# A change to a kernel

A Trainium2 kernel in raw Bass for eight cores. Each change is traced through the code before it is run; then its result is given, and at the end why.

## The inputs

From the reference program:

~~~python
D_MODEL = 1024
BATCH = 2
SEQ = 8192
DEPTH = 1
GRID_W = 64
CTX_LEN = 256
HEAD_DIM = 64
N_Q_HEADS = 8
N_KV_HEADS = 2
GQA_GROUP = N_Q_HEADS // N_KV_HEADS
WINDOW = 128
BLOCK = 128
ROPE_BASE = 10000.0
ROPE_PAIRS = HEAD_DIM // 4
N_GMLP_GROUPS = 8
GMLP_GROUP_DIM = 64
GMLP_WIDTH = N_GMLP_GROUPS * GMLP_GROUP_DIM
CHUNK = 128
FFN_HIDDEN = ((8 * D_MODEL // 3 + 255) // 256) * 256
Q_W = N_Q_HEADS * HEAD_DIM
KV_W = N_KV_HEADS * HEAD_DIM
IN_SPLITS = (Q_W, Q_W + KV_W, Q_W + 2 * KV_W, Q_W + 2 * KV_W + GMLP_WIDTH,
             Q_W + 2 * KV_W + 2 * GMLP_WIDTH, Q_W + 2 * KV_W + 2 * GMLP_WIDTH + D_MODEL)
IN_W = Q_W + 2 * KV_W + 2 * GMLP_WIDTH + 2 * D_MODEL
LN_EPS = 1e-5
NEG_INF = -1e30
DEEPNORM_ALPHA = (2 * DEPTH) ** 0.25
DEEPNORM_BETA = (8 * DEPTH) ** -0.25
kernel_name = 'hybrid_window_gqa_gmlp_dit_block'
def setup_inputs(seed: int = 0) -> dict:
    key = jax.random.key(seed)
    ks = jax.random.split(key, 21)
    f32 = jnp.float32
    def nrm(k, shape, s):
        return jax.random.normal(k, shape, f32) * s
    return {
        'x': nrm(ks[0], (BATCH, SEQ, D_MODEL), 1.0),
        'c': nrm(ks[1], (BATCH, D_MODEL), 1.0),
        'ctx': nrm(ks[2], (BATCH, CTX_LEN, D_MODEL), 1.0),
        'c_ctx': nrm(ks[3], (D_MODEL,), 1.0),
        'w_ada': nrm(ks[4], (DEPTH, D_MODEL, 6 * D_MODEL), 0.5 * D_MODEL ** -0.5),
        'b_ada': nrm(ks[5], (DEPTH, 6 * D_MODEL), 0.02),
        'w_in': nrm(ks[6], (DEPTH, D_MODEL, IN_W), D_MODEL ** -0.5),
        'attn_sink': nrm(ks[7], (DEPTH, N_Q_HEADS), 0.5),
        'gmlp_ln_g': 1.0 + nrm(ks[8], (DEPTH, GMLP_WIDTH), 0.02),
        'gmlp_ln_b': nrm(ks[9], (DEPTH, GMLP_WIDTH), 0.02),
        'w_spatial': nrm(ks[10], (DEPTH, N_GMLP_GROUPS, CHUNK, CHUNK), CHUNK ** -0.5),
        'b_spatial': 1.0 + nrm(ks[11], (DEPTH, N_GMLP_GROUPS, CHUNK), 0.02),
        'w_branch_a': nrm(ks[12], (DEPTH, Q_W, D_MODEL), Q_W ** -0.5),
        'w_branch_b': nrm(ks[13], (DEPTH, GMLP_WIDTH, D_MODEL), GMLP_WIDTH ** -0.5),
        'w_out': nrm(ks[14], (DEPTH, D_MODEL, D_MODEL), DEEPNORM_BETA * D_MODEL ** -0.5),
        'ln1_g': 1.0 + nrm(ks[15], (DEPTH, D_MODEL), 0.02),
        'ln1_b': nrm(ks[16], (DEPTH, D_MODEL), 0.02),
        'w_ffn_in': nrm(ks[17], (DEPTH, D_MODEL, 2 * FFN_HIDDEN), D_MODEL ** -0.5),
        'w_ffn_out': nrm(ks[18], (DEPTH, FFN_HIDDEN, D_MODEL), DEEPNORM_BETA * FFN_HIDDEN ** -0.5),
        'ln2_g': 1.0 + nrm(ks[19], (DEPTH, D_MODEL), 0.02),
        'ln2_b': nrm(ks[20], (DEPTH, D_MODEL), 0.02),
    }
~~~

## The kernel

This version passes the check below. Parts that the changes do not touch are left out, as marked.

~~~python
import numpy as np
from contextlib import ExitStack
import concourse.bass as bass
import concourse.mybir as mybir
from concourse.bass_utils import run_bass_kernel_spmd
F32 = mybir.dt.float32
BF16 = mybir.dt.bfloat16
AF = mybir.ActivationFunctionType
ALU = mybir.AluOpType
NCORES = 8
D = 1024
T = 2048
NT = 16
TH = 2304
NTH = 18
CTX = 256
# ... lines 17 to 27 left out
class Op:
    __slots__ = ('id', 'eng', 'fn', 'deps', 'dur', 'lat', 'prio', 'dma', 'bytes', 'succ', 'npred', 'ready', 'pos',
                 'need', 'vc', 'vdma', 'sem', 'semval', 'tick', 'est', 'last')
class Rec:
    def __init__(self):
        self.calls = []
    def __getattr__(self, name):
        def f(*a, **kw):
            self.calls.append((name, a, kw))
            return self
        return f
# ... lines 39 to 45 stand in the diff
        self.ops = []
        self.cells = {}
    @staticmethod
    def is_ap(x):
        return hasattr(x, 'ap') and hasattr(x, 'offset') and hasattr(x, 'tensor')
    def cells_of(self, ap):
# ... lines 52 to 55 left out
        if name not in ('arena', 'psum'):
            n = 1 + sum(s * (k - 1) for s, k in dims)
            return [(name, i) for i in range(off // (128 * D), (off + n - 1) // (128 * D) + 1)]
# ... lines 59 to 76 left out
    def free(ap):
        n = 1
        for s, k in list(ap.ap)[1:]:
            n *= int(k)
        return n
    def cost(self, eng, name, a, kw, out, ins):
# ... lines 83 to 92 left out
            return 0.2 + max(n, self.free(ins[0])) / 985.0
        if eng == 'dve':
            if name == 'bn_stats':
                return 0.155 + self.free(ins[0]) / 960.0
# ... lines 97 to 103 stand in the diff
                return 0.1 + n / 1200.0
            if name == 'tensor_tensor':
                if kw.get('op') == ALU.pow:
                    return 0.56
# ... lines 108 to 111 left out
    def packets(eng, src, dst):
        total = 1
        for _, k in dst.ap:
            total *= int(k)
        run = 1
        for st, k in reversed([(int(a), int(b)) for a, b in dst.ap][1:]):
# ... lines 118 to 120 left out
        esz = 4 if (src if eng == 'pool' else dst).dtype == F32 else 2
# ... lines 122 to 126 left out
    def op(self, eng, fn, dur=None, prio=None, after=(), order=()):
# ... lines 128 to 130 left out
        o.id = len(self.ops)
# ... lines 132 to 138 left out
        for name, a, kw in rec.calls:
# ... lines 140 to 155 left out
        o.dur = total if dur is None else dur
# ... lines 157 to 199 left out
    def schedule(self):
# ... lines 201 to 213 left out
        order = {e: [] for e in self.ENG}
# ... lines 215 to 300 left out
        self.order = order
        self.est = max(free.values())
    def emit(self, nc, es):
        self.schedule()
        ops, order = self.ops, self.order
# ... lines 306 to 323 left out
        for o in seq:
# ... lines 325 to 342 left out
            if o.dma:
                bits[o.id] = ndma
                for k, last in enumerate(sem_last):
# ... lines 346 to 350 left out
                else:
                    o.sem = len(sem_last)
                    o.semval = 16
                    sem_last.append(o)
# ... lines 355 to 387 left out
def build_nc(debug_stop=None):
    nc = bass.Bass("TRN2", target_bir_lowering=False)
    es = ExitStack()
    G = Graph()
    def din(name, shape):
        return nc.dram_tensor(name, list(shape), F32, kind="ExternalInput").ap()
    xh = din("xh", [TH, D])
    ctxb = din("ctxb", [CTX, D])
    cvec_d = din("cvec", [128, 16])
    wada_d = din("wada", [24, 128, 8 * 256])
    badac_d = din("badac", [128, 128])
    badabc_d = din("badabc", [128, 2048])
    wqk_d = din("wqk", [5, 128, 8 * 128])
    wu_d = din("wu", [4, 128, 8 * 128])
    wv_d = din("wv", [128, 8 * 128])
    wvb_d = din("wvb", [128, 8 * 512])
    wc1_d = din("wc1", [8, 128, 24 * 128])
    wout_d = din("wout", [128, 8 * 1024])
    wst_d = din("wst", [128, 8 * 128])
    bsbc_d = din("bsbc", [128, 512])
    wff1_d = din("wff1", [NR, 128, 8 * 512])
    wff2_d = din("wff2", [NR, 128, FG * 1024])
    ropec_d = din("ropec", [128, TH])
    ropes_d = din("ropes", [128, TH])
    masks_d = din("masks", [128, 4 * 128])
    ident_d = din("ident", [128, 128])
    perm_d = din("perm", [128, 128])
    esink_d = din("esink", [128, 8])
    glgc_d = din("glgc", [128, 8])
# ... lines 417 to 421 left out
    arena = es.enter_context(nc.sbuf_tensor("arena", [128, ARENA_BYTES // 2], BF16))
    psum = es.enter_context(nc.psum_tensor("psum", [128, 4096], F32))
    def at(kib, dtype, *shape):
        off = int(kib * KB)
        esz = 4 if dtype == F32 else 2
        n = int(np.prod(shape))
        assert off % 32 == 0 and off + n * esz <= ARENA_BYTES, (off, n * esz)
        a = arena[:, off // 2: off // 2 + n * esz // 2]
        if dtype == F32:
            a = a.bitcast(F32)
        if len(shape) == 2:
            a = a.rearrange('p (a b) -> p a b', a=shape[0])
        elif len(shape) == 3:
            a = a.rearrange('p (a b c) -> p a b c', a=shape[0], b=shape[1])
        elif len(shape) == 4:
            a = a.rearrange('p (a b c d) -> p a b c d', a=shape[0], b=shape[1], c=shape[2])
        return a
    def bk(i, n=1):
        return psum[:, i * 512:(i + n) * 512]
    def bkb(i):
        return psum[:, i * 512:(i + 1) * 512].bitcast(BF16)
    def flat(a):
        return a.rearrange('p a b -> p (a b)') if len(a.shape) == 3 else a
    cst = [0]
    def const(dtype, *shape):
        esz = 4 if dtype == F32 else 2
        off = cst[0]
        cst[0] += (int(np.prod(shape)) * esz + 31) // 32 * 32
        return at(off / KB, dtype, *shape)
    ident = const(BF16, 128)
    perm = const(BF16, 128)
    masks = const(BF16, 4, 128)
    esink = const(F32, 8)
# ... lines 455 to 458 left out
    sc = const(BF16, 16)
    glgc = const(F32, 8)
    bias2 = const(F32, 4, 128)
    g2bc = const(F32, 1024)
    neghalf = const(F32, 8)
    NST = 12
    stt = const(F32, NST, 16)
    mvr = const(F32, NST, 8)
# ... lines 467 to 473 stand in the diff
    merged = [at(94, BF16, 8, 8, 128), at(126, BF16, 8, 8, 128)]
    kT = at(120, BF16, TH)
    kcT = at(124.5, BF16, CTX)
    vaug = at(125, BF16, NTH, 2, 66)
    vcaug = at(129.75, BF16, 2, 2, 66)
    vnp = [at(102, BF16, 8, 512), at(131, BF16, 8, 512)]
# ... lines 480 to 489 stand in the diff
    wu = at(154, BF16, 4, 8, 128)
    wvb = at(162, BF16, 8, 512)
    hcT = at(170, BF16, 8, CTX)
    ropec = at(174, F32, TH)
    ropes = at(183, F32, TH)
    qraw = [at(192 + i, BF16, 512) for i in range(2)]
    rt = [at(194 + 4 * i, F32, 2, 512) for i in range(2)]
    g1bc = at(202, F32, 1024)
    bslice = [at(206, F32, 256), at(148, F32, 256)]
    wada1b = [at(88, BF16, 8, 256), at(194, BF16, 8, 256)]
    scb = at(170, BF16, 8, 128)
    PT = [at(78, BF16, 5, 8, 128), at(110, BF16, 5, 8, 128)]
    sbt = [at(166, F32, 512), at(172, F32, 512)]
    yatm = [at(168 + i, BF16, 512) for i in range(2)]
    wc1 = [at(x, BF16, 24, 128) for x in (154, 160, 142, 182, 188)]
    th = [at(150, F32, 2, 512), at(174, F32, 2, 512), at(178, F32, 2, 512)]
    woutb = at(182, BF16, 8, 1024)
    wstage = at(198, F32, 1024)
    xr2 = [at(46, F32, D), at(62, F32, D)]
    ln1g = at(50, F32, D)
    ln1b = at(66, F32, D)
    xnb2 = [at(166 + 2 * i, BF16, D) for i in range(2)]
    w1 = [at(198, BF16, 8, 512), at(142, BF16, 8, 512), at(158, BF16, 8, 512)]
    w2 = [at(x, BF16, FG, 1024) for x in (54, 58, 70, 74, 46)]
    w2st = [at(170, F32, 512), at(180, F32, 512)]
    sgb = [at(172 + 2 * i, F32, 512) for i in range(2)]
    actb = [at(x, BF16, FG, 1024) for x in (176, 150, 154, 50, 62, 66)]
    y0 = [at(182 + 4 * i, F32, D) for i in range(2)]
# ... lines 518 to 527 stand in the diff
            def f(e, i0=i0):
                for i in range(i0, min(i0 + part, n)):
                    r = e.matmul(out, lhsT=pairs[i][0], rhs=pairs[i][1], start=(i == 0), stop=(i == n - 1))
                return r
            o = G.op('pe', f)
        return o
    st_i = [0]
    def stats(src, n, both=False):
        s = st_i[0] % NST
        st_i[0] += 1
        st, mv = stt[:, s], mvr[:, s]
        for i in range(n // 512):
# ... lines 540 to 552 stand in the diff
        def __call__(self):
            self.i += 1
            return self.b[(self.i - 1) % len(self.b)]
    def col_block(h, w, bank):
        kind, q = {0: 0, 1: 1, 3: 2, 4: 3}[h // 4], h % 4
        pm = bk(bank)[:, 0:4]
        def f(e):
            for s in range(2):
                for k in range(8):
                    r = e.matmul(pm[:, 2 * s:2 * s + 2], lhsT=w[:, k, s * 128:(s + 1) * 128], rhs=sc[:, k:16:8],
                                 start=(k == 0), stop=(k == 7))
            return r
        G.op('pe', f, dur=16 * 0.055)
        dst, ba = modc[:, kind, q, 0:4], badac[:, kind, q, 0:4]
        if kind in (1, 3):
            G.op('dve', lambda e: e.scalar_tensor_tensor(out=dst, in0=pm, scalar=1.0, in1=ba, op0=ALU.add, op1=ALU.add))
        else:
            G.op('dve', lambda e: e.tensor_tensor(out=dst, in0=pm, in1=ba, op=ALU.add))
    def bc_block(h, w, bank):
        which, q = (0, h - 8) if h < 12 else (1, h - 20)
        gi = which * 4 + q
        pb = bk(bank)[:, 0:256]
        bsl = bslice[h % 2]
        load(bsl, badabc_d[:, gi * 256:(gi + 1) * 256])
        mm(pb, [(scb[:, k, :], w[:, k, :]) for k in range(8)])
        dst = (g2bc if which else g1bc)[:, q * 256:(q + 1) * 256]
        G.op('dve', lambda e: e.tensor_tensor(out=dst, in0=pb, in1=bsl, op=ALU.add))
        if which == 0:
            G.op('dve', lambda e: e.tensor_scalar(out=dst, in0=dst, scalar1=0.5, scalar2=None, op0=ALU.mult))
    def mcol(kind, chunk, which):
# ... lines 583 to 610 stand in the diff
                    out=dst, in_=pt, func=AF.Identity, scale=sc_, bias=sh_))
            else:
                G.op('dve', lambda e, pt=pt, dst=dst, sc_=sc_, sh_=sh_: e.tensor_scalar(
                    out=dst, in0=pt, scalar1=sc_, scalar2=sh_, op0=ALU.mult, op1=ALU.add))
    qk_i = [0]
    def qk_unit(m, hcol, n, dst, banks, pbanks):
        pq, ps = bk(banks())[:, 0:n], bk(pbanks())[:, 0:n]
        r = qk_i[0] % 2
        qk_i[0] += 1
        mm(pq, [(wqk[:, m, k, :], hT[:, k, hcol:hcol + n]) for k in range(8)])
        qr = qraw[r][:, 0:n]
        a, b_ = rt[r][:, 0, 0:n], rt[r][:, 1, 0:n]
        G.op('act', lambda e: e.activation(out=qr, in_=pq, func=AF.Copy))
        G.op('pe', lambda e: e.matmul(ps, lhsT=perm, rhs=qr, start=True, stop=True))
        G.op('dve', lambda e: e.tensor_tensor(out=a, in0=pq, in1=ropec[:, hcol:hcol + n], op=ALU.mult))
        G.op('dve', lambda e: e.tensor_tensor(out=b_, in0=ps, in1=ropes[:, hcol:hcol + n], op=ALU.mult))
        G.op('pool', lambda e: e.tensor_tensor(out=dst, in0=a, in1=b_, op=ALU.add))
    def k_unit(g, banks, pbanks=None):
# ... lines 629 to 635 stand in the diff
        dst = (vaug if kind == 'x' else vcaug)[:, ti, :, 0:64]
        pv = bk(banks())[:, 0:128]
        mm(pv, [(src[:, k, ti * 128:(ti + 1) * 128], wv[:, k, :]) for k in range(8)], 8)
        G.op('act', lambda e: e.activation(out=dst, in_=pv.rearrange('p (a b) -> p a b', a=2), func=AF.Copy))
    def kc_unit(banks):
        pq = bk(banks())[:, 0:CTX]
        mm(pq, [(wqk[:, 4, k, :], hcT[:, k, :]) for k in range(8)])
        G.op('act', lambda e: e.activation(out=kcT, in_=pq, func=AF.Copy))
# ... lines 644 to 667 stand in the diff
            ks = srcs[s][0]
            def f(e, b0=b0, ks=ks):
                for kv in range(2):
                    i = e.matmul(bk(b0 + kv), lhsT=ks[kv * 64:(kv + 1) * 64, :], rhs=qT[kv * 64:(kv + 1) * 64, g, :, tt],
                                 start=True, stop=True)
                return i
            G.op('pe', f, dur=0.23)
            G.op('act', lambda e, s=s, b0=b0: e.activation(out=flat(P[:, s]), in_=bk(b0, 2), func=AF.Exp, scale=0.125),
                 after=gelus[-1:])
            if s in (0, 2):
                mi = (0 if j == 0 else 1) if s == 0 else (3 if j == NT - 1 else 2)
                G.op('dve', lambda e, s=s, mi=mi: e.tensor_tensor(
                    out=P[:, s], in0=P[:, s], in1=masks[:, mi:mi + 1, :].to_broadcast([128, 8, 128]), op=ALU.mult))
        pf = bk(bk_misc())
        def f(e):
            for c in range(4):
                for gi in range(2):
                    i = e.matmul(pf[gi * 64:(gi + 1) * 64, c * 128:(c + 1) * 128],
                                 lhsT=vn(j)[:, (2 * c + gi) * 64:(2 * c + gi + 1) * 64], rhs=wst[:, 2 * c + gi, :],
                                 start=True, stop=True)
            return i
        G.op('pe', f, dur=0.25)
        sb = sbt[j % 2]
        for c in range(4):
            G.op('dve', lambda e, c=c: e.scalar_tensor_tensor(
                out=sb[:, c * 128:(c + 1) * 128], in0=pf[:, c * 128:(c + 1) * 128], scalar=glgc[:, c:c + 1],
                in1=bias2[:, c, :], op0=ALU.mult, op1=ALU.add))
        G.op('dve', lambda e: e.tensor_tensor(out=ybT[:, g, :, tt], in0=sb.rearrange('p (a b) -> p a b', a=4),
                                              in1=guT[:, g, :, tt], op=ALU.mult))
        ya = yatm[j % 2]
        ob = bk(4).rearrange('p (g d) -> p g d', g=4)
        for kv in range(2):
            def f(e, kv=kv):
                for h in range(4):
                    for s in range(5):
                        i = e.matmul(ob[:, h, 0:65], lhsT=P[:, s, kv * 4 + h, :], rhs=srcs[s][1][:, kv, 0:65],
                                     start=(s == 0), stop=(s == 4))
                return i
            G.op('pe', f, dur=20 * 0.038)
            dn = dens[:, j % 2, kv]
            G.op('dve', lambda e, kv=kv, dn=dn: e.tensor_tensor(out=dn[:, 0:4], in0=ob[:, :, 64], in1=esk[:, 4 * kv:4 * kv + 4],
                                                                op=ALU.add))
            G.op('dve', lambda e, dn=dn: e.reciprocal(out=dn[:, 4:8], in_=dn[:, 0:4]))
            G.op('dve', lambda e, kv=kv, dn=dn: e.tensor_tensor(
                out=ya[:, kv * 256:(kv + 1) * 256].rearrange('p (g d) -> p g d', g=4), in0=ob[:, :, 0:64],
                in1=dn[:, 4:8].unsqueeze(2).to_broadcast([128, 4, 64]), op=ALU.mult))
        pt = bkb(bk_misc())
        def f(e):
            for c in range(4):
                i = e.transpose(pt[:, c * 128:(c + 1) * 128], ya[:, c * 128:(c + 1) * 128], ident)
            return i
        G.op('pe', f, dur=0.25)
        G.op('dve', lambda e: e.tensor_copy(out=yaT[:, g, :, tt], in_=pt[:, 0:512].rearrange('p (a b) -> p a b', a=4)))
# ... lines 721 to 723 left out
    def c1_load(i):
        cast_load(flat(c1_slot(i)), wc1_d[i % 8])
    def c1_unit(i, g, banks):
        w = c1_slot(i)
# ... lines 728 to 734 stand in the diff
            G.op('act', lambda e, x=x, pg=pg: e.activation(out=t2[:, x], in_=pg, func=AF.Tanh, scale=0.5))
        for x, y in enumerate((yaT, ybT)):
            pa = bk(banks())
            mm(pa, [(w[:, 4 * x + k, :], y[:, g, k, :]) for k in range(4)])
            G.op('dve', lambda e, x=x, pa=pa: e.scalar_tensor_tensor(out=t2[:, x], in0=t2[:, x], scalar=1.0, in1=pa,
                                                                     op0=ALU.add, op1=ALU.mult))
        dst = merged[g // 2][:, 4 * (g % 2):4 * (g % 2) + 4, m, :]
        G.op('pool', lambda e: e.tensor_tensor(
            out=dst, in0=t2[:, 0].rearrange('p (a b) -> p a b', a=4),
            in1=t2[:, 1].rearrange('p (a b) -> p a b', a=4), op=ALU.add))
    def wout_step(k):
        load(wstage, wout_d[:, k * 1024:(k + 1) * 1024])
# ... lines 747 to 753 stand in the diff
            hs = slice(half * 512, (half + 1) * 512)
            mm(pm, [(merged[t // 8][:, t % 8, k, :], woutb[:, k, hs]) for k in range(8)])
            G.op('dve', lambda e, pm=pm, hs=hs: e.scalar_tensor_tensor(out=w[:, hs], in0=x[:, hs], scalar=ALPHA, in1=pm,
                                                                       op0=ALU.mult, op1=ALU.add))
        rstd, nmr = stats(w, 1024, True)
        G.op('act', lambda e: e.activation(out=w, in_=w, func=AF.Identity, scale=rstd, bias=nmr))
        G.op('pool', lambda e: e.tensor_tensor(out=w, in0=w, in1=ln1g, op=ALU.mult))
        G.op('pool', lambda e: e.tensor_tensor(out=w, in0=w, in1=ln1b, op=ALU.add))
        rstd2, nmr2 = stats(w, 1024, True)
# ... lines 763 to 766 left out
        for h in range(2):
            def f(e, h=h):
                pt = bkb(tb[h]).rearrange('p (c t q) -> p c t q', c=4, t=2)
                for c in range(4):
                    r = e.transpose(pt[:, c, p], xn[:, (4 * h + c) * 128:(4 * h + c + 1) * 128], ident)
                return r
            G.op('pe', f, dur=4 * 0.058)
        if p:
            for c in range(8):
                pt = bkb(tb[c // 4])[:, (c % 4) * 256:(c % 4 + 1) * 256]
                G.op('act', lambda e, c=c, pt=pt: e.activation(
                    out=h2T[:, c, (t - 1) * 128:(t + 1) * 128], in_=pt, func=AF.Identity,
                    scale=mcol(3, c, 0), bias=mcol(2, c, 0)))
    def load_w1(i):
        cast_load(flat(w1[i % 3]), wff1_d[i % NR])
    w2st_i = [0]
    def load_w2(i):
        for q in range(2 * FG):
            stg = w2st[w2st_i[0] % 2]
            w2st_i[0] += 1
            fi, hs = q // 2, slice((q % 2) * 512, (q % 2 + 1) * 512)
# ... lines 788 to 818 left out
    G.finals = []
    held = []
    def tail(t, b0):
# ... lines 822 to 825 left out
        st, mv = stt[:, s], mvr[:, s]
# ... lines 827 to 829 left out
        if t == NT - 1:
# ... lines 831 to 836 left out
            for h in range(2):
                G.op('dve', lambda e, h=h: e.scalar_tensor_tensor(
                    out=bk(b0 + h), in0=bk(b0 + h), scalar=mv[:, 0:1], in1=ln2g[:, half(h)], op0=ALU.subtract,
                    op1=ALU.mult))
            held[0]()
            for h in range(2):
                G.op('dve', lambda e, h=h: e.scalar_tensor_tensor(
                    out=acc[:, half(h)], in0=bk(b0 + h), scalar=rs, in1=ln2b[:, half(h)], op0=ALU.mult,
                    op1=ALU.add))
                G.finals.append(load(out_d[t * 128:(t + 1) * 128, half(h)], acc[:, half(h)]))
            return
        for h in range(2):
            G.op('dve', lambda e, h=h: e.scalar_tensor_tensor(
                out=bk(b0 + h), in0=bk(b0 + h), scalar=1.0, in1=acc[:, half(h)], op0=ALU.mult, op1=ALU.add,
                accum_out=st[:, h:h + 1]))
        G.op('dve', lambda e: e.tensor_scalar(out=mv[:, 0:1], in0=st[:, 0:1], scalar1=st[:, 1:2], scalar2=-1.0 / D,
                                              op0=ALU.add, op1=ALU.mult))
        G.op('act', lambda e: e.activation(out=junk, in_=bk(b0, 2), func=AF.Square, bias=mv[:, 0:1], scale=1.0,
                                           accum_out=st[:, 8:9]))
        yy = bk(b0, 2) if t == NT - 2 else y
        G.op('dve', lambda e: e.scalar_tensor_tensor(out=yy, in0=bk(b0, 2), scalar=mv[:, 0:1], in1=ln2g, op0=ALU.add,
                                                     op1=ALU.mult))
        G.op('dve', lambda e: e.tensor_scalar(out=rs, in0=st[:, 8:9], scalar1=1.0 / D, scalar2=EPS, op0=ALU.mult,
                                              op1=ALU.add))
        G.op('pool', lambda e: e.tensor_tensor(out=rs, in0=rs, in1=neghalf[:, 0:1], op=ALU.pow))
        def close():
            if t == NT - 2:
                G.op('dve', lambda e: e.scalar_tensor_tensor(out=acc, in0=yy, scalar=rs, in1=ln2b, op0=ALU.mult,
                                                             op1=ALU.add))
            else:
                G.op('act', lambda e: e.activation(out=acc, in_=y, func=AF.Copy, scale=rs))
                G.op('pool', lambda e: e.tensor_tensor(out=acc, in0=acc, in1=ln2b, op=ALU.add))
            G.finals.append(load(out_d[t * 128:(t + 1) * 128, :], acc))
        if t == NT - 2:
            held.append(close)
        else:
# ... lines 873 to 950 stand in the diff
            i = e.matmul(pr[(g % 2) * 64:(g % 2 + 1) * 64, (g // 2) * 128:(g // 2 + 1) * 128], lhsT=ones, rhs=wst[:, g, :],
                         start=True, stop=True)
        return i
    G.op('pe', f)
    for c in range(4):
        G.op('dve', lambda e, c=c: e.scalar_tensor_tensor(
            out=bias2[:, c, :], in0=pr[:, c * 128:(c + 1) * 128], scalar=glgc[:, 4 + c:5 + c], in1=bias2[:, c, :],
            op0=ALU.mult, op1=ALU.add))
    G.op('act', lambda e: e.activation(out=esk, in_=esink, func=AF.Exp), after=gelus[-1:])
    B67 = Banks(6, 7)
    k_unit(2, B67, bk_misc)
# ... lines 962 to 972 stand in the diff
                if vs:
                    v_unit(vs.pop(0), B67)
    c1_load(0)
    c1_load(1)
    for f in fill:
        f()
    for i in range(2, 5):
        c1_load(i)
    c1 = [(m, 0) for m in range(4)]
    for m in range(8):
# ... lines 983 to 989 stand in the diff
        if g == 1 and m < 3:
            c1_load(m + 5)
        if g == 1 and m >= 5:
            c1_load(m + 3)
        if g == 1 and m == 4:
            for k in range(8):
                wout_step(k)
# ... lines 997 to 1004 stand in the diff
    B0126 = Banks(0, 1, 2, 6)
    for m in range(8):
        c2(m, B34)
# ... lines 1008 to 1013 left out
    B4 = Banks(4)
# ... lines 1015 to 1019 left out
    for half in range(2):
        base = half * NR
        sets = [(0, 1), (2, 3), (4, 5), (6, 7), (8, 9, 10)] if half == 0 else [(0, 1), (2, 3), (4, 5), (6, 7, 8, 9, 10)]
        seq.append((half, [tuple(base + r for r in s) for s in sets]))
    GUB = Banks(0, 1, 6)
# ... lines 1025 to 1038 left out
        todo.append([u for i in s for u in gu_round(i)])
# ... lines 1040 to 1050 left out
    for n, s in enumerate(allsets):
        half = s[0] // NR
        fill = list(todo[n + 1]) if n + 1 < len(todo) else []
        per = -(-len(fill) // 8)
# ... lines 1055 to 1058 left out
        for q in range(8):
            t = 8 * half + q
            tick()
            if n == len(allsets) - 1:
                b0 = (2, 4, 0, 6)[q % 4]
            else:
                b0 = 2 if n < 2 or dn_i[0] % 2 == 0 else 4
            dn(s, t, b0, lastset)
            dn_i[0] += 1
            lo, hi = q * per, (q + 1) * per
            if n == len(allsets) - 2:
                lo, hi = q * 3 // 2, (q + 1) * 3 // 2 if q < 7 else len(fill)
            if n < 3 and q == 6:
                hi = lo
            elif n < 3 and q == 7:
                lo -= per
            for u in fill[lo:hi]:
# ... lines 1076 to 1082 left out
        if n == 1:
            load(ln2g, ln2g_d)
            load(ln2b, ln2b_d)
    G.emit(nc, es)
    es.close()
# ... lines 1088 to 1094 stand in the diff
    C = np.zeros((64, TH), np.float64)
    Sg = np.zeros((64, TH), np.float64)
    for d in range(64):
        p_ = rows if d < 32 else cols
# ... lines 1099 to 1101 left out
        C[d] = np.cos(ang)
        Sg[d] = -np.sin(ang) if dd < 16 else np.sin(ang)
    C = C.astype(np.float32)
    Sg = Sg.astype(np.float32)
    return np.concatenate([C, C], 0), np.concatenate([Sg, Sg], 0)
def _perm_matrix():
    P = np.zeros((128, 128), np.float32)
# ... lines 1109 to 1114 left out
def prep_inputs(inp):
    f = lambda a: np.ascontiguousarray(np.asarray(a, dtype=np.float32))
# ... lines 1117 to 1124 left out
    def ktile(w):
        n = w.shape[1]
        return np.ascontiguousarray(w.reshape(8, 128, n).transpose(1, 0, 2)).reshape(128, 8 * n)
# ... lines 1128 to 1133 left out
    wqk = pieces(w_in[:, qkcols])
    wu = pieces(w_in[:, 768:1280])
    wv = ktile(w_in[:, 640:768])
    wvb = ktile(w_in[:, 1280:1792])
# ... lines 1138 to 1148 left out
    wst = np.ascontiguousarray(w_s.transpose(2, 0, 1)).reshape(128, 8 * 128)
# ... lines 1150 to 1154 left out
    glgc = np.ascontiguousarray(np.concatenate([glg.reshape(4, 128).T, glb.reshape(4, 128).T], 1))
    badac = np.zeros((128, 4, 4, 8), np.float32)
    for kind, off in enumerate((0, 1024, 3072, 4096)):
        col = b_ada[off:off + 1024].reshape(4, 2, 128).transpose(2, 0, 1)
        for which in range(2):
            badac[:, kind, :, which:4:2] = col
    badac = badac.reshape(128, 128)
    badabc = np.ascontiguousarray(np.broadcast_to(
        np.concatenate([b_ada[2048:3072], b_ada[5120:6144]])[None, :], (128, 2048)))
    wff1 = np.zeros((NR, 128, 8, 512), np.float32)
    wff2 = np.zeros((NR, 128, FG, 1024), np.float32)
# ... lines 1166 to 1174 left out
    ident = np.eye(128, dtype=np.float32)
    perm = _perm_matrix()
    ki = np.arange(128)[:, None]
    qi = np.arange(128)[None, :]
    maskP = (ki >= qi).astype(np.float32)
    maskN = (ki <= qi).astype(np.float32)
    zero = np.zeros((128, 128), np.float32)
    bc = lambda v: np.ascontiguousarray(np.broadcast_to(v[None, :], (128, v.shape[0])))
    shared = dict(wada=wada_t, badac=badac, badabc=badabc, wqk=wqk, wu=wu, wv=wv, wvb=wvb, wc1=wc1, wout=wout_t,
                  wst=wst, bsbc=bsbc, wff1=wff1, wff2=wff2, ident=ident, perm=perm, esink=bc(sink),
                  glgc=glgc, ln1g=bc(ln1g), ln1b=bc(ln1b), ln2g=bc(ln2g), ln2b=bc(ln2b))
    in_maps = []
    for core in range(NCORES):
        b = core // 4
        seg = core % 4
        start = seg * T
        xhalo = np.zeros((TH, D), np.float32)
# ... lines 1192 to 1197 stand in the diff
        rc, rs = _rope_tables(start)
        mk = np.stack([zero if seg == 0 else maskP, maskP, maskN, zero if seg == 3 else maskN], 1).reshape(128, 512)
        m = dict(shared)
        m.update(xh=xhalo, ctxb=np.ascontiguousarray(ctx[b]), cvec=cv, ropec=rc, ropes=rs, masks=np.ascontiguousarray(mk))
        in_maps.append(m)
    return in_maps
_NC_CACHE = {}
def kernel(**inputs):
# ... lines 1206 to 1209 left out
    res = run_bass_kernel_spmd(nc, in_maps, core_ids=list(range(NCORES)))
    out = np.zeros((2, SEQ, D), np.float32)
    for core in range(NCORES):
        b = core // 4
        seg = core % 4
        out[b, seg * T:(seg + 1) * T] = res.results[core]["out"]
    return out
~~~

## The check

Each version is built for the chip and then run in the instruction-level simulator with its race detector on. The run must end, and the outputs must be finite and agree with the reference within bounds. A version can fail by a data race, a semaphore race, a deadlock, NaN or inf, wrong values, a read of memory that it has not written, or a refusal by the build. The simulator fills memory that was never written with NaN and refuses most reads of bytes that still belong to an earlier tile.

## Change 1, to the kernel above

~~~diff
--- before.py
+++ after.py
@@ -39,7 +39,7 @@
 class Graph:
     ENG = ('pe', 'act', 'dve', 'pool', 'sp')
     ENGINES = 16.0
-    MARGIN = 1.0
+    MARGIN = 2.0
     PEMARGIN = 0.2
     XMARGIN = 0.15
     def __init__(self):
@@ -97,7 +97,7 @@
             fast = half_in and out.dtype == BF16 and name in ('tensor_tensor', 'tensor_copy')
             fast |= name == 'tensor_scalar' and not ps_in
             if name == 'scalar_tensor_tensor' and not ps_in and not half_in:
-                return 0.2 + n / 455.0
+                return 0.2 + n / 960.0
             return (0.2 if name == 'scalar_tensor_tensor' else 0.155) + n / (1920.0 if fast else 960.0)
         if eng == 'pool':
             if name == 'memset':
@@ -467,7 +467,7 @@
     dens = const(F32, 2, 2, 8)
     assert cst[0] <= 10 * KB, cst[0]
     hT = at(10, BF16, 8, TH)
-    h2T = hT[:, :, 128:128 + T]
+    h2T = hT[:, :, 0:T]
     qT = yaT = at(46, BF16, 4, 4, 512)
     guT = ybT = at(62, BF16, 4, 4, 512)
     xmid = [at(78 + 4 * t, F32, D) for t in range(NT)]
@@ -480,10 +480,11 @@
     wst = at(139, BF16, 8, 128)
     ones = at(141, BF16, 64)
     wada0 = [at(46 + 4 * i, BF16, 8, 256) for i in range(8)]
-    NXR = 4
-    xr = [at(78 + 4 * i, F32, D) for i in range(NXR)]
-    wada1 = [at(94 + 4 * i, BF16, 8, 256) for i in range(2)]
-    xnb = [at(110 + 2 * i, BF16, D) for i in range(2)]
+    xr = [at(x, F32, D) for x in (78, 82, 86, 90, 102, 106, 131, 135)]
+    def xslot(n):
+        return xr[n if n < 8 else n % 4]
+    wada1 = [at(98, BF16, 8, 256), at(88, BF16, 8, 256)]
+    xnb = [at(x, BF16, D) for x in (110, 112, 94, 96)]
     gvb = [at(114 + 2 * i, F32, 512) for i in range(3)]
     wqk = at(142, BF16, 5, 8, 128)
     wv = at(152, BF16, 8, 128)
@@ -518,10 +519,22 @@
     junk = at(190, F32, D)
     ln2b = at(166, F32, D)
     ln2g = at(194, F32, D)
-    def load(dst, src, **kw):
-        return G.op('sp', lambda e: e.dma_start(out=dst, in_=src), **kw)
-    def cast_load(dst, src, **kw):
-        return G.op('pool', lambda e: e.dma_start(out=dst, in_=src, max_dma_last_dim=4096), **kw)
+    spq = []
+    def load(dst, src, queued=False, **kw):
+        if queued and spq:
+            kw['order'] = spq[-1:]
+        o = G.op('sp', lambda e: e.dma_start(out=dst, in_=src), **kw)
+        if queued:
+            spq.append(o)
+        return o
+    fifo = []
+    def cast_load(dst, src, queued=False, **kw):
+        if queued and fifo:
+            kw['order'] = list(kw.get('order', ())) + fifo[-1:]
+        o = G.op('pool', lambda e: e.dma_start(out=dst, in_=src, max_dma_last_dim=4096), **kw)
+        if queued:
+            fifo.append(o)
+        return o
     def mm(out, pairs, part=4):
         n = len(pairs)
         for i0 in range(0, n, part):
@@ -540,13 +553,12 @@
             G.op('dve', lambda e, i=i: e.bn_stats(out=st[:, 6 * i:6 * i + 6], in_=src[:, 512 * i:512 * i + 512]))
         G.op('dve', lambda e: e.bn_aggr(out=mv[:, 0:2], in_=st[:, 0:6 * (n // 512)]))
         G.op('dve', lambda e: e.tensor_scalar(out=mv[:, 2:3], in0=mv[:, 1:2], scalar1=EPS, scalar2=None, op0=ALU.add))
-        G.op('dve', lambda e: e.tensor_scalar(out=mv[:, 5:6], in0=mv[:, 0:1], scalar1=-1.0, scalar2=None, op0=ALU.mult))
         G.op('pool', lambda e: e.tensor_tensor(out=mv[:, 3:4], in0=mv[:, 2:3], in1=neghalf[:, 0:1], op=ALU.pow))
         if both:
-            G.op('pool', lambda e: e.tensor_scalar(out=mv[:, 4:5], in0=mv[:, 5:6], scalar1=mv[:, 3:4], scalar2=1.0,
+            G.op('pool', lambda e: e.tensor_scalar(out=mv[:, 4:5], in0=mv[:, 0:1], scalar1=mv[:, 3:4], scalar2=-1.0,
                                                    op0=ALU.mult, op1=ALU.mult))
             return mv[:, 3:4], mv[:, 4:5]
-        return mv[:, 3:4], mv[:, 5:6]
+        return mv[:, 3:4], mv[:, 0:1]
     class Banks:
         def __init__(self, *b):
             self.b, self.i = b, 0
@@ -583,28 +595,34 @@
         i = (chunk % 2) * 2 + which
         return modc[:, kind, chunk // 2, i:i + 1]
     tiles = [('x', i) for i in range(NTH)] + [('c', i) for i in range(2)]
-    def a1_pair(i, b0, split, after=(), loads=True):
-        which = 0 if tiles[2 * i][0] == 'x' else 1
-        for p in range(2):
-            n = 2 * i + p
-            kind, ti = tiles[n]
-            src, dst = xr[n % NXR], xnb[n % 2]
-            if loads:
-                load(src, (ctxb if which else xh)[ti * 128:(ti + 1) * 128, :], after=after)
-            rstd, neg = stats(src, 1024)
-            G.op('pool', lambda e, src=src, dst=dst, rstd=rstd, neg=neg: e.tensor_scalar(
-                out=dst, in0=src, scalar1=neg, scalar2=rstd, op0=ALU.add, op1=ALU.mult))
-            for h in range(2):
-                def f(e, h=h, dst=dst, p=p):
-                    pt = bkb(b0 + h).rearrange('p (c t q) -> p c t q', c=4, t=2)
-                    for c in range(4):
-                        r = e.transpose(pt[:, c, p], dst[:, (4 * h + c) * 128:(4 * h + c + 1) * 128], ident)
-                    return r
-                G.op('pe', f, dur=4 * 0.058)
-        ti = tiles[2 * i][1]
+    def x_load(n, **kw):
+        kind, ti = tiles[n]
+        src = (ctxb if kind == 'c' else xh)[ti * 128:(ti + 1) * 128, :]
+        if 4 <= n < 8:
+            return cast_load(xslot(n), src, queued=True, **kw)
+        return load(xslot(n), src, queued=True, **kw)
+    nx = [0]
+    def a1(first, n, banks, split=False):
+        kind, ti = tiles[first]
+        which = 0 if kind == 'x' else 1
+        w = 128 * n
+        xs = []
+        for i in range(n):
+            src, dst = xslot(first + i), xnb[nx[0] % 4]
+            nx[0] += 1
+            rstd, mu = stats(src, 1024)
+            G.op('pool', lambda e, src=src, dst=dst, rstd=rstd, mu=mu: e.tensor_scalar(
+                out=dst, in0=src, scalar1=mu, scalar2=rstd, op0=ALU.subtract, op1=ALU.mult))
+            xs.append(dst)
         for c in range(8):
-            pt = bkb(b0 + c // 4)[:, (c % 4) * 256:(c % 4 + 1) * 256]
-            dst = (hcT if which else hT)[:, c, ti * 128:(ti + 2) * 128]
+            pt = bk(banks())[:, 0:w]
+            def f(e, c=c, pt=pt):
+                for i in range(n):
+                    r = e.matmul(pt[:, i * 128:(i + 1) * 128], lhsT=xs[i][:, c * 128:(c + 1) * 128], rhs=ident,
+                                 start=True, stop=True)
+                return r
+            G.op('pe', f, dur=n * 0.058)
+            dst = (hcT if which else hT)[:, c, ti * 128:ti * 128 + w]
             sc_, sh_ = mcol(1, c, which), mcol(0, c, which)
             if c % 2 == 0 or not split:
                 G.op('act', lambda e, pt=pt, dst=dst, sc_=sc_, sh_=sh_: e.activation(
@@ -629,7 +647,7 @@
         n = 512 if g < 4 else 256
         qk_unit(4, g * 512, n, kT[:, g * 512:g * 512 + n], banks, pbanks or banks)
     def q_unit(m, g, banks, pbanks=None):
-        qk_unit(m, 128 + g * 512, 512, qT[:, g, m, :], banks, pbanks or banks)
+        qk_unit(m, g * 512, 512, qT[:, g, m, :], banks, pbanks or banks)
     def v_unit(n, banks):
         kind, ti = tiles[n]
         src = hT if kind == 'x' else hcT
@@ -644,24 +662,25 @@
     gelus = []
     def u_unit(m, g, banks):
         pq = bk(banks())
-        mm(pq, [(wu[:, m, k, :], hT[:, k, 128 + g * 512:128 + (g + 1) * 512]) for k in range(8)])
+        mm(pq, [(wu[:, m, k, :], hT[:, k, g * 512:(g + 1) * 512]) for k in range(8)])
         gelus.append(G.op('act', lambda e: e.activation(out=guT[:, g, m, :], in_=pq, func=AF.Gelu_apprx_tanh)))
     def vn(t):
         return vnp[t // 8][:, t % 8]
     def vb_unit(t, banks):
         pq = bk(banks())
-        mm(pq, [(hT[:, k, (t + 1) * 128:(t + 2) * 128], wvb[:, k, :]) for k in range(8)])
+        mm(pq, [(hT[:, k, t * 128:(t + 1) * 128], wvb[:, k, :]) for k in range(8)])
         gv = gvb[t % 3]
         gelus.append(G.op('act', lambda e: e.activation(out=gv, in_=pq, func=AF.Gelu_apprx_tanh)))
-        rstd, neg = stats(gv, 512)
-        G.op('pool', lambda e: e.tensor_scalar(out=vn(t), in0=gv, scalar1=neg, scalar2=rstd, op0=ALU.add, op1=ALU.mult))
+        rstd, mu = stats(gv, 512)
+        G.op('pool', lambda e: e.tensor_scalar(out=vn(t), in0=gv, scalar1=mu, scalar2=rstd, op0=ALU.subtract, op1=ALU.mult))
     att_i = [0]
     bk_qk = Banks(0, 2)
     bk_misc = Banks(5)
     def att(j):
         g, tt = j // 4, slice((j % 4) * 128, (j % 4 + 1) * 128)
         P = PT[j % 2]
-        srcs = [(kT[:, (j + s) * 128:(j + s + 1) * 128], vaug[:, j + s]) for s in range(3)]
+        where = [j - 1 if j else NT, j, j + 1 if j < NT - 1 else NT + 1]
+        srcs = [(kT[:, p * 128:(p + 1) * 128], vaug[:, p]) for p in where]
         srcs += [(kcT[:, s * 128:(s + 1) * 128], vcaug[:, s]) for s in range(2)]
         for s in (0, 2, 1, 3, 4):
             b0 = bk_qk()
@@ -728,7 +747,7 @@
         m = i % 8
         t2 = th[c1_i[0] % 3]
         c1_i[0] += 1
-        ht = slice(128 + g * 512, 128 + (g + 1) * 512)
+        ht = slice(g * 512, (g + 1) * 512)
         for x in range(2):
             pg = bk(banks())
             mm(pg, [(w[:, 8 + 8 * x + k, :], hT[:, k, ht]) for k in range(8)])
@@ -747,7 +766,7 @@
         G.op('pool', lambda e: e.tensor_tensor(out=woutb[:, k, :], in0=wstage, in1=g1bc, op=ALU.mult))
     def c2(t, banks):
         x = xr2[t % 2]
-        load(x, xh[(t + 1) * 128:(t + 2) * 128, :])
+        load(x, xh[t * 128:(t + 1) * 128, :])
         w = xmid[t]
         for half in range(2):
             pm = bk(banks())
@@ -873,78 +892,121 @@
             close()
     load(cvec, cvec_d)
     load(flat(badac.rearrange('p a b c -> p a (b c)')), badac_d)
+    for n in range(4):
+        x_load(n)
     G.op('pool', lambda e: e.memset(neghalf, -0.5))
-    cast_load(ident, ident_d)
-    cast_load(perm, perm_d)
     G.op('act', lambda e: e.activation(out=sc, in_=cvec, func=AF.Silu))
-    for i, h in enumerate((0, 4, 1, 5, 2, 6, 3, 7)):
-        wl = cast_load(flat(wada0[i]), wada_d[h])
-        col_block(h, wada0[i], i % 2)
-    for m in (4, 0, 1, 2, 3):
-        lq = cast_load(flat(wqk[:, m]), wqk_d[m])
-    for m in range(4):
-        lu = cast_load(flat(wu[:, m]), wu_d[m])
+    first = (0, 4, 1, 5, 2, 6, 3, 7)
+    def first_load(i):
+        return cast_load(flat(wada0[i]), wada_d[first[i]], queued=True)
+    first_load(0)
+    cast_load(ident, ident_d, queued=True)
+    for i in range(1, 6):
+        first_load(i)
+    cast_load(flat(wu[:, 0]), wu_d[0], queued=True)
+    cast_load(flat(wu[:, 1]), wu_d[1], queued=True)
+    first_load(6)
+    l0 = first_load(7)
+    cast_load(flat(wu[:, 2]), wu_d[2], queued=True)
+    cast_load(flat(wu[:, 3]), wu_d[3], queued=True)
+    cast_load(flat(wqk[:, 4]), wqk_d[4], queued=True)
+    cast_load(perm, perm_d, queued=True)
     def rope_load(a, b, after):
-        load(ropec[:, a:b], ropec_d[:, a:b], after=after)
-        load(ropes[:, a:b], ropes_d[:, a:b], after=after)
-    def x_load(n):
-        return cast_load(xr[n % NXR], xh[n * 128:(n + 1) * 128, :], order=[lu])
-    a1_pair(0, 2, True)
-    a1_pair(1, 4, True)
-    a1_pair(2, 6, True)
-    rope_load(0, 640, [lq])
-    lx = [x_load(n) for n in range(6, 10)]
-    rope_load(640, 1152, [lu])
-    lw = cast_load(flat(wv), wv_d, order=lx)
-    lv = cast_load(flat(wvb), wvb_d, order=[lw])
-    cast_load(flat(masks), masks_d, order=[lv])
-    lw = cast_load(flat(wst), wst_d, order=[lv])
-    load(esink, esink_d, after=[lv])
-    load(glgc, glgc_d, after=[lv])
-    load(flat(bias2), bsbc_d, after=[lv])
+        load(ropec[:, a:b], ropec_d[:, a:b], queued=True, after=after)
+        load(ropes[:, a:b], ropes_d[:, a:b], queued=True, after=after)
+    a1(0, 4, Banks(2, 3, 4, 5, 6, 7), True)
+    for i in range(8):
+        col_block(first[i], wada0[i], i % 2)
+    rope_load(0, 512, [l0])
+    x_load(4)
+    x_load(5)
+    cast_load(flat(wqk[:, 0]), wqk_d[0], queued=True)
+    x_load(6)
+    lq = cast_load(flat(wqk[:, 1]), wqk_d[1], queued=True)
+    x_load(7)
+    cast_load(flat(wqk[:, 2]), wqk_d[2], queued=True)
+    lx = cast_load(flat(wqk[:, 3]), wqk_d[3], queued=True)
+    lw = cast_load(flat(wv), wv_d, queued=True)
+    lv = cast_load(flat(wvb), wvb_d, queued=True)
+    rope_load(512, 1024, [lq])
+    for n in range(8, 12):
+        x_load(n, after=[lx])
     G.op('pool', lambda e: e.memset(vaug[:, :, :, 64:66], 1.0))
     G.op('pool', lambda e: e.memset(vcaug[:, :, :, 64:66], 1.0))
     G.op('pool', lambda e: e.memset(ones, 1.0))
     ada = [12, 13, 14, 15, 16, 17, 18, 19, 8, 9, 10, 11, 20, 21, 22, 23]
-    ada_i = [0]
+    ada_i, ada_n = [0], [0]
+    def ada_slot(i):
+        return (wada1 if i < 8 else wada1b)[i % 2]
+    def ada_load():
+        i = ada_n[0]
+        ada_n[0] += 1
+        if i < 16:
+            cast_load(flat(ada_slot(i)), wada_d[ada[i]], order=[lw])
     def ada_step(bank):
         i = ada_i[0]
         ada_i[0] += 1
-        w = (wada1 if i < 8 else wada1b)[i % 2]
-        cast_load(flat(w), wada_d[ada[i]], after=[lw])
-        (bc_block if ada[i] // 4 in (2, 5) else col_block)(ada[i], w, bank)
+        if i < 16:
+            (bc_block if ada[i] // 4 in (2, 5) else col_block)(ada[i], ada_slot(i), bank)
+            ada_load()
     A2B = Banks(0, 1, 2, 3, 4, 5)
-    for g in range(4):
-        if g == 0:
-            a1_pair(3, 6, False, loads=False)
-        elif g < 3:
-            a1_pair(2 * g + 2, 6, False, after=[lv], loads=g > 1)
-            if g == 1:
-                rope_load(1152, 1664, [lv])
-                rope_load(1664, TH, [lw])
-            a1_pair(2 * g + 3, 6, False, after=[lv])
-            if g == 1:
-                a1_pair(9, 6, False, after=[lw])
-        else:
-            a1_pair(8, 6, False)
-        if g < 2:
-            k_unit(g, A2B)
-            for m in range(4):
-                q_unit(m, g, A2B)
+    B67 = Banks(6, 7)
+    def qk(g):
+        k_unit(g, A2B)
         for m in range(4):
-            u_unit(m, g, A2B)
-            if g:
-                if m < 3 and ada_i[0] < 8:
-                    ada_step(A2B())
-        for t in range(4 * g, 4 * g + 4):
-            vb_unit(t, A2B)
-            if g < 2:
-                v_unit(t, A2B)
-        if g == 1:
-            kc_unit(A2B)
-            v_unit(18, A2B)
-            v_unit(19, A2B)
-            G.op('dve', lambda e: e.tensor_copy(out=scb, in_=sc[:, 0:8].unsqueeze(2).to_broadcast([128, 8, 128])))
+            q_unit(m, g, A2B)
+    for m in range(4):
+        u_unit(m, 0, A2B)
+    k_unit(0, A2B)
+    for m in range(2):
+        q_unit(m, 0, A2B)
+    a1(4, 4, B67)
+    for m in range(2, 4):
+        q_unit(m, 0, A2B)
+    for m in range(4):
+        u_unit(m, 1, A2B)
+    qk(1)
+    for n in range(12, 16):
+        lx = x_load(n)
+    cast_load(flat(wst), wst_d, queued=True, after=[lx])
+    lw = cast_load(flat(masks), masks_d, queued=True)
+    rope_load(1024, TH, [lx])
+    load(esink, esink_d, after=[lw])
+    load(glgc, glgc_d, after=[lw])
+    load(flat(bias2), bsbc_d, after=[lw])
+    for t in range(8):
+        vb_unit(t, A2B)
+        v_unit(t, A2B)
+        if t == 3:
+            a1(8, 4, B67)
+    for m in range(4):
+        u_unit(m, 2, A2B)
+    for n in range(16, 20):
+        x_load(n)
+    for t in range(8, 12):
+        vb_unit(t, A2B)
+    a1(12, 4, B67)
+    ada_load()
+    for m in range(4):
+        u_unit(m, 3, A2B)
+        if m == 1:
+            ada_load()
+        if m == 3:
+            ada_step(A2B())
+        if m == 0:
+            a1(16, 2, B67)
+        if m == 2:
+            a1(18, 2, B67)
+    for t in range(12, 16):
+        vb_unit(t, A2B)
+        if t % 2:
+            ada_step(A2B())
+    kc_unit(A2B)
+    v_unit(18, A2B)
+    v_unit(19, A2B)
+    k_unit(4, A2B)
+    v_unit(16, A2B)
+    G.op('dve', lambda e: e.tensor_copy(out=scb, in_=sc[:, 0:8].unsqueeze(2).to_broadcast([128, 8, 128])))
     pr = bk(A2B())
     def f(e):
         for g in range(8):
@@ -962,11 +1024,12 @@
     v_unit(8, B67)
     v_unit(9, B67)
     fill = [lambda m=m: q_unit(m, 2, B67, bk_misc) for m in range(4)]
-    fill += [lambda: k_unit(3, B67, bk_misc), lambda: k_unit(4, B67, bk_misc)]
+    fill += [lambda: k_unit(3, B67, bk_misc)]
     fill += [lambda m=m: q_unit(m, 3, B67, bk_misc) for m in range(4)]
-    vs = list(range(10, 18))
+    vs = [10, 11, 12, 13, 14, 15, 17]
     for j in range(4):
         att(j)
+        ada_step(bk_misc())
         for q in range(3):
             if fill:
                 fill.pop(0)()
@@ -983,7 +1046,9 @@
         c1 += [(m, 1)] + ([(m + 4, 0)] if m < 4 else [])
     wo = 0
     att(4)
+    ada_step(bk_misc())
     att(5)
+    ada_step(bk_misc())
     nj = 6
     for n, (m, g) in enumerate(c1):
         c1_unit(m, g, B67)
@@ -997,8 +1062,7 @@
         if nj < NT:
             att(nj)
             nj += 1
-        if ada_i[0] < 16:
-            ada_step(bk_misc())
+        ada_step(bk_misc())
     load(ln1g, ln1g_d)
     load(ln1b, ln1b_d)
     B34 = Banks(3, 4)
@@ -1088,7 +1152,7 @@
     nc._graph = G
     return nc
 def _rope_tables(start):
-    pos = np.arange(start - 128, start - 128 + TH)
+    pos = np.concatenate([np.arange(start, start + T), np.arange(start - 128, start), np.arange(start + T, start + T + 128)])
     rows = (pos // 64).astype(np.float64)
     cols = (pos % 64).astype(np.float64)
     inv = 10000.0 ** (-np.arange(16, dtype=np.float64) / 16)
@@ -1192,6 +1256,7 @@
         lo = max(start - 128, 0)
         hi = min(start + T + 128, SEQ)
         xhalo[lo - (start - 128): hi - (start - 128)] = x[b, lo:hi]
+        xhalo = np.concatenate([xhalo[128:128 + T], xhalo[0:128], xhalo[128 + T:]], 0)
         cv = np.zeros((128, 16), np.float32)
         cv[:, 0:8] = c[b].reshape(8, 128).T
         cv[:, 8:16] = c_ctx.reshape(8, 128).T
~~~

### Trace

1. The hunks in order.
   - `MARGIN` and one `cost` constant change. These feed scheduling only.
   - `h2T` becomes `hT[:, :, 0:T]`.
   - `xr` grows to eight slots with `xslot`. `wada1` moves to 98 and 88 KiB. `xnb` gets four slots at 110, 112, 94 and 96.
   - `load` and `cast_load` gain `queued`, which adds order edges.
   - `stats` loses the negated mean in `mv[:, 5:6]` and returns the mean.
   - `a1_pair` becomes `x_load` plus `a1`, with identity matmuls into one fp32 bank per chunk.
   - The columns of q, u, vb, c1 and c2 lose the 128 offset. `att` gets `where`.
   - The setup sequence is rewritten, with `ada_load` prefetching and `ada_step` spread differently.
   - The `fill` and `vs` lists change. The host tables and `xhalo` are reordered.

2. Is the reordering of the halo consistent? `xhalo` becomes main 0..2047, left halo at 2048..2175, right halo at 2176..2303. `_rope_tables` concatenates positions in the same order. `where` picks `j - 1 if j else NT`, so tile 16 is the left halo, and `NT + 1` = 17 is the right one. For j=0 it is 16,0,1; for j=7 it is 6,7,8; for j=15 it is 14,15,17. The masks still take s=0 as previous and s=2 as next. `c2` loads `xh[t*128...]`, which is main tile t. This place holds.

3. Are the statistics signs right? Formerly the code added `neg`; now `op0=ALU.subtract` with `mu` = `mv[:, 0:1]`, then the multiply by rstd. With `both`, `mv[:, 4:5]` = mean * rstd * -1.0, the same value as before. Nothing printed reads column 5 any more. The signs agree.

4. Is the matmul transpose legal? `lhsT=xs[i][:, c*128:(c+1)*128]`, `rhs=ident`, both bf16, `start=True, stop=True`; the output is 128 fp32 columns. With n=4 the output spans 512 fp32, exactly one 2 KiB bank, and the four groups use disjoint columns that each finish in one matmul. The Trainium skill's PSUM page says that `first_mm` clears bits and not data, so the earlier columns survive. lhsT.T @ identity is the transpose. Closed.

5. Slot addresses. `xr[0..3]` = 78-82, 82-86, 86-90, 90-94 KiB; `xr[4..7]` = 102-106, 106-110, 131-135, 135-139. `xslot(n)` returns `xr[n if n < 8 else n % 4]`. So tiles 8, 12 and 16 all take slot 0, and 11, 15 and 19 all take slot 3. Each slot needs its reader traced ahead of its next load.

6. First trips. `x_load` 0..3 are traced, then `a1(0, 4, ...)` reads slots 0..3. `x_load` 4..7 fill slots 4..7. `x_load` 8..11 refill slots 0..3 after the reads of `a1(0, ...)`. Then `a1(4, 4, B67)` reads slots 4..7. All of these come in the right order, and `vb_unit(0)`, which writes `vnp[0]` at 102-110, is traced after `a1(4, ...)`.

7. Middle trip. After `qk(1)` stands `for n in range(12, 16): lx = x_load(n)`. It writes slots 12%4=0 to 15%4=3. Which op has read tiles 8..11 by then? The only `a1(8, 4, B67)` is inside the later `for t in range(8)` loop, under `if t == 3`. So tiles 12..15 are loaded over tiles 8..11 before any op reads those.

8. Could some mechanism let `a1(8, ...)` see the older contents? `Graph.op` records the accesses of each op as it is called; its dependency lines are left out. The kernel before the change relies on call order: `lx = [x_load(n) for n in range(6, 10)]` comes after the reads of tiles 2..5 and before those of 6..9. The `queued` argument adds only order between loads, so it puts the load of 12 behind that of 8 and does not hold it for a reader. Under call order, the `bn_stats` and the normalisation in `a1(8, ...)` read slots 0..3 after tiles 12..15 have landed. hT columns 1024..1535 then hold the normalised tiles 12..15.

9. Next trip. `for n in range(16, 20): x_load(n)` is traced after `u_unit(m, 2)` and before `a1(12, 4, B67)`. Slots 0..3 then hold both halo tiles and both context tiles when `a1(12, ...)` reads them. hT columns 1536..2047 hold halo and context data under x modulation. The same fault occurs a second time.

10. Last trip, with `wada1[1]` at 88-92. The second `ada_load()`, index 1, is traced at `m == 1`, ahead of `a1(18, 2, B67)` at `m == 2`. Tile 18 is in 86-90 and tile 19 in 90-94. The weights overwrite the upper half of one context tile and the lower half of the other. The bf16 pairs read as fp32 stay finite because the high half of each word is a small normal weight.

11. Prefetch of the ada blocks. Step k consumes index k, then loads k+2. Step 6 loads index 8 into `ada_slot(8)` = `wada1b[0]` = 88 KiB, while index 7 waits unread in `wada1[1]` = 88 KiB. Step 7 then calls `col_block(19, ...)` with the weights of block 8, so `modc` kind 3, q=3 is wrong for channels 768..1023.

12. Would this show as a race or as garbage memory instead? Every overlap in steps 7 to 11 lies in `arena`, whose accesses are recorded per op, so the accesses are ordered, merely in the wrong sequence. The bytes read are all written. Halo tiles that are zero on the edge cores give variance 0 plus `EPS`, so the power stays finite. No NaN follows from this.

13. Remaining places. The queue edges each point to an earlier op in call order, so they form no cycle that the printed lines show. `k_unit(4)` and `v_unit(16)` come after `a1(16, ...)`; `vs` ends in 17, and 16 is done earlier, so all eighteen v tiles are covered. q for groups 2 and 3 is in `fill`. Pool operands are in SBUF. `x_load(4..7)` uses the pool DMA with fp32 on both sides, the form already used by the old `x_load`.

14. Weighing. The certain fault met first is the refill of slots 0..3 ahead of `a1(8, ...)`: 512 of the 2048 tokens on each core take the hidden state of other tokens, and the next 512 take halo and context data. The misplaced ada weights add to it. These values are finite and ordered but belong to the wrong tiles, and their effect is far above rounding. The forecast is a run that ends with finite outputs that disagree with the reference.

Verdict before the run: it gives wrong values (chance of passing: 4 in 100).

### Result

The version read memory that it had not written, or went out of bounds.

~~~text
RuntimeError: Attempt to read data for sbuf tensor arena (id: 6) accessed memory that's uninitialized
~~~

## Trying a fix

The message names `arena` (id 6) and unwritten bytes; it gives no offset or operation. The change traces `a1(0, 4, Banks(2, 3, 4, 5, 6, 7), True)` before the eight `col_block` calls. Its closing operations take scale and bias from `mcol(1, c, which)` and `mcol(0, c, which)`, columns of `modc`. Only `col_block` writes those, so under call order the first reads precede every write; `modc` likely lies in `arena`. The old code ran `col_block` first. The repair must put those writes ahead. The same slip stands elsewhere, and steps 7, 9, 10 and 11 of the trace name it: tiles 8 to 15 and 18 to 19 are overwritten unread, and block index 8 replaces index 7 at 88. Consumers move ahead of refills, and `wada1b` swaps its slots.

~~~diff
--- before.py
+++ after.py
@@ -498,5 +498,5 @@
     g1bc = at(202, F32, 1024)
     bslice = [at(206, F32, 256), at(148, F32, 256)]
-    wada1b = [at(88, BF16, 8, 256), at(194, BF16, 8, 256)]
+    wada1b = [at(194, BF16, 8, 256), at(88, BF16, 8, 256)]
     scb = at(170, BF16, 8, 128)
     PT = [at(78, BF16, 5, 8, 128), at(110, BF16, 5, 8, 128)]
@@ -915,7 +915,7 @@
         load(ropec[:, a:b], ropec_d[:, a:b], queued=True, after=after)
         load(ropes[:, a:b], ropes_d[:, a:b], queued=True, after=after)
-    a1(0, 4, Banks(2, 3, 4, 5, 6, 7), True)
     for i in range(8):
         col_block(first[i], wada0[i], i % 2)
+    a1(0, 4, Banks(2, 3, 4, 5, 6, 7), True)
     rope_load(0, 512, [l0])
     x_load(4)
@@ -967,4 +967,5 @@
         u_unit(m, 1, A2B)
     qk(1)
+    a1(8, 4, B67)
     for n in range(12, 16):
         lx = x_load(n)
@@ -978,17 +979,15 @@
         vb_unit(t, A2B)
         v_unit(t, A2B)
-        if t == 3:
-            a1(8, 4, B67)
     for m in range(4):
         u_unit(m, 2, A2B)
+    a1(12, 4, B67)
     for n in range(16, 20):
         x_load(n)
     for t in range(8, 12):
         vb_unit(t, A2B)
-    a1(12, 4, B67)
     ada_load()
     for m in range(4):
         u_unit(m, 3, A2B)
-        if m == 1:
+        if m == 2:
             ada_load()
         if m == 3:
@@ -996,5 +995,5 @@
         if m == 0:
             a1(16, 2, B67)
-        if m == 2:
+        if m == 1:
             a1(18, 2, B67)
     for t in range(12, 16):
~~~

All eight `col_block` writes now precede the first `mcol` read, and each reused x slot is consumed before its refill. Index 8 goes to 194 in step 6, at `att(3)`; the nine `fill` units that use `rt` are traced by `att(2)`, so those bytes are free. Index 9 takes 88 after step 7 has read it. No buffer grows. The left-out scheduler and semaphore assignment remain the main risk, since the new queue edges have not yet been run to the end. Chance of passing: 77 in 100.

The patched version passed the check.

The run confirms that the five hunks together pass the check; the patched version was not run on a chip. They cure the fault. The hunks for steps 7, 9, 10 and 11 are not proven singly. Given up are the place of `a1(0, 4, ...)` ahead of the `col_block` loop, that of `a1(8, 4, B67)` inside the first `vb_unit` loop and that of `a1(12, 4, B67)` after the second; the second `ada_load()` is called one `u_unit` later, and `a1(18, 2, B67)` one earlier. "traced by `att(2)`" is false: `fill.pop(0)()` follows `att(j)`, so the last three come after `att(2)`, before `att(3)`. "Overwritten unread" holds only for tiles 8 to 11: `a1(8, 4, B67)` read tiles 12 to 15, and `a1(12, 4, B67)` read tiles 16 to 19, each in place of its own tiles, before those bytes were overwritten.

## Why change 1 failed

The deciding rule is the kernel's own: the graph takes the direction of a dependency from call order, so a write called later waits behind the read and cannot feed it. The lines of `Graph.op` that build the dependencies and the definition of `modc` are left out; the printed calls and the run of the patched version agree with the rule. Before the change, the loop with `col_block(h, wada0[i], i % 2)` stood ahead of `a1_pair(0, 2, True)`, which protected the reads.

A chip is harmed too: columns 0 to 511 of `hT` would be scaled and shifted by whatever bytes lay there. No chip run shows it.

The trace in hindsight. No step visited the move of `a1(0, 4, ...)` ahead of the `col_block` loop. Step 6 named that call but followed only the `xr` slots and the `vnp[0]` write over two of them. Step 12 then stated "The bytes read are all written" without asking who writes `modc` before `mcol` reads it; that sentence is false. Step 8 had already set out the call-order rule that decides this.

Step 14 therefore ranked the wrong fault first. The refills of steps 7 and 9 and the overwrites of steps 10 and 11 do follow from the code, but come later, and no run showed them, since the failing run stopped first. The patched version has none of them: tiles 12 to 15 load after `a1(8, 4, B67)`, tiles 16 to 19 after `a1(12, 4, B67)`, the second `ada_load()` comes after `a1(18, 2, B67)`, and `wada1b` starts at 194.

To carry over. When a change reorders calls in a graph that takes dependencies from call order, list every on-chip operand of the calls that change places, per-partition scale and bias included, and find the writer of each read among the earlier calls; for each write, see that every reader of the old contents is called before it.
